# A change to a kernel

A Trainium2 kernel in Tile for eight cores. Each change is traced through the code before it is run; then its result is given, and at the end why.

## The inputs

From the reference program:

~~~python
D_MODEL = 1024
BATCH = 1
SEQ = 2048
DEPTH = 1
CTX_LEN = 256
GRID_W = 64
CHUNK = 128
ROWS_PER_CHUNK = CHUNK // GRID_W
GM_HEADS = 8
GM_HEAD_DIM = 128
GM_WIDTH = GM_HEADS * GM_HEAD_DIM
SSD_HEADS = 16
SSD_HEAD_DIM = 64
SSD_WIDTH = SSD_HEADS * SSD_HEAD_DIM
SSD_STATE = 128
SSD_GROUPS = 2
SSD_HPG = SSD_HEADS // SSD_GROUPS
SSD_CONV = 5
SSD_CHUNK = 128
CONV_CH = SSD_WIDTH + 2 * SSD_GROUPS * SSD_STATE
SSD_IN_WIDTH = SSD_WIDTH + CONV_CH + 2 * SSD_HEADS
MIX_WIDTH = GM_WIDTH + SSD_WIDTH
IN_WIDTH = 2 * GM_WIDTH + SSD_IN_WIDTH
FFN_HIDDEN = -(-8 * D_MODEL // (3 * 256)) * 256
N_MOD = 6
EPS = 1e-6
kernel_name = "hybrid_gmlp_ssd_dit_block"
_first_inputs = setup_float32
_narrow_inputs = setup_float32
~~~

The reference program's inputs, by name, type and shape, before any split over the cores:

~~~text
x: bfloat16 [1, 2048, 1024]
c: bfloat16 [1, 1024]
ctx: bfloat16 [1, 256, 1024]
c_ctx: bfloat16 [1024]
w_ada: bfloat16 [1, 1024, 6144]
b_ada: bfloat16 [1, 6144]
norm1_w: bfloat16 [1, 1024]
w_in: bfloat16 [1, 1024, 4640]
gm_norm_w: bfloat16 [1, 1024]
gm_ws: bfloat16 [1, 8, 128, 128]
gm_bs: bfloat16 [1, 8, 128]
conv_w: bfloat16 [1, 5, 1536]
conv_b: bfloat16 [1, 1536]
ssd_A_log: bfloat16 [1, 2, 16]
ssd_dt_bias: bfloat16 [1, 2, 16]
ssd_D: bfloat16 [1, 16]
ssd_norm_w: bfloat16 [1, 1024]
w_out: bfloat16 [1, 2048, 1024]
norm2_w: bfloat16 [1, 1024]
ffn_w13: bfloat16 [1, 1024, 5632]
ffn_w2: bfloat16 [1, 2816, 1024]
final_norm_w: bfloat16 [1024]
~~~

## The kernel

This version passes the check below. Parts that the changes do not touch are left out, as marked.

~~~python
import concourse.bass as bass
import concourse.tile as tile
from concourse import mybir
from concourse.libnrt import PhysicalAddress, get_dma_mask_from_physical, logical_to_physical_core_id
from concourse.kernels.custom_comms.mesh import tile_mesh_allgather_device, tile_mesh_alltoall_device
F32 = mybir.dt.float32
BF = mybir.dt.bfloat16
I32 = mybir.dt.int32
AF = mybir.ActivationFunctionType
ALU = mybir.AluOpType
AX = mybir.AxisListType
RG = [list(range(8))]
EPS = 1e-6
ds = bass.ds
def input_shard_spec():
    return {}
def kernel(tc, ins, outs):
    nc = tc.nc
    V, S, T, P = nc.vector, nc.scalar, nc.tensor, nc.gpsimd
    out = outs[0]
    x = ins["x"][:, :, :].rearrange("b t d -> (b t) d")
    ctx = ins["ctx"][:, :, :].rearrange("b t d -> (b t) d")
# ... lines 23 to 27 left out
    PEB = (1, 3, 5, 8, 9, 10, 11)
    pid = nc.sync.partition_id()
    pidv = nc.vector.partition_id()
    from contextlib import ExitStack
    with ExitStack() as st, nc.allow_non_contiguous_dma(reason="param slices"):
        const = st.enter_context(tc.tile_pool(name="const", bufs=1))
        wp = st.enter_context(tc.tile_pool(name="wp", bufs=7))
        qp = st.enter_context(tc.tile_pool(name="qp", bufs=1))
        small = st.enter_context(tc.tile_pool(name="small", bufs=2))
        psum = st.enter_context(tc.tile_pool(name="psum", bufs=1, space=bass.MemoryType.PSUM))
        def mm():
            return psum.tile([128, 512], F32, tag="mm", name="mm", bufs=2)
        def pj():
            return psum.tile([128, 512], F32, tag="pj", name="pj", bufs=2)
        def trp(shape, dt=BF, tag="tr"):
            return psum.tile(shape, dt, tag=tag, name="trp", bufs=2 if tag == "op" else 1)
        def yps():
            return psum.tile([128, 512], F32, tag="y", name="yps", bufs=1)
        def ops():
            return psum.tile([128, 512], F32, tag="op", name="ops", bufs=2)
        ssd = st.enter_context(tc.tile_pool(name="ssd", bufs=1))
        def q4(shape, dt, name):
            return qp.tile(shape, dt, tag="q4", name=name, bufs=8)
        def q2(shape, dt, name):
            return qp.tile(shape, dt, tag="q2", name=name, bufs=11)
        def w8(shape, name):
            return wp.tile(shape, BF, tag="w8", name=name)
        def after(later, earlier, sync=False):
            tc.add_manual_dep(later.ins, earlier.ins.name,
                              mybir.DependencyInfo(mybir.DependencyClass.Sync if sync else mybir.DependencyClass.NoSync,
                                                   mybir.DependencyReason.DATA), reason="order")
        def load(dst, src, dep=None, eng=None):
            i = (eng or nc.sync).dma_start(out=dst, in_=src)
            if dep is not None:
                after(i, dep, True)
            return i
        def wload(src, kind, dep=None):
            t = w8([128, 8, 512], kind)
            load(t[:], src, dep=dep)
            return t
        junk = const.tile([1, 4], F32, name="junk")
        def arrived(ap):
            return P.tensor_copy(out=junk[:, 0:1], in_=ap)
        def rows(eng, t, r0, name, n):
            a = ins[name]
            nd = len(a.shape)
            a = a[tuple(slice(None) for _ in range(nd))]
            if nd == 3:
                a = a.rearrange("a b c -> (a b c)")
            elif nd == 2:
                a = a.rearrange("a b -> (a b)")
            eng.dma_start(out=t[r0:r0 + n, :], in_=a.rearrange("(r c) -> r c", c=128))
        def feat_t(xns, kk, tag):
            tp = trp([128, 4, 256], tag=tag)
            for i in range(2):
                for k in range(4):
                    T.transpose(tp[:, k, i * 128:(i + 1) * 128], xns[i][:, (kk * 4 + k) * 128:(kk * 4 + k + 1) * 128], ident[:])
            return tp
        def feat_e(tp, kk, v, dst, off):
            for k in range(4):
                q = kk * 4 + k
                if kk:
                    S.activation(out=dst[:, q, off:off + 256], in_=tp[:, k], func=AF.Identity, scale=scs[:, v, q:q + 1], bias=shs[:, v, q:q + 1])
                else:
                    V.tensor_scalar(out=dst[:, q, off:off + 256], in0=tp[:, k], scalar1=scs[:, v, q:q + 1], scalar2=shs[:, v, q:q + 1], op0=ALU.mult, op1=ALU.add)
        last_r = [None]
        def rstd_of(ms, p=128, order=None):
            w = ms.shape[1]
            r = small.tile([128, 16], F32, tag="rr", name="rr", bufs=3)
            i = S.activation(out=r[0:p, 0:w], in_=ms, func=AF.Ln, bias=epsb[0:p])
            if order is not None:
                after(i, order)
            last_r[0] = S.activation(out=r[0:p, 0:w], in_=r[0:p, 0:w], func=AF.Exp, scale=-0.5)
            return r[0:p, 0:w]
        def rstd_v(ms, fill=()):
            w = ms.shape[1]
            fill = iter(fill)
            t = small.tile([128, 4, 16], F32, tag="rp", name="rp", bufs=3)
# ... lines 106 to 112 left out
            for _ in range(2):
                if w == 1:
                    V.tensor_scalar(out=b, in0=y, scalar1=y, scalar2=xe, op0=ALU.mult, op1=ALU.mult)
                else:
                    V.tensor_tensor(out=a, in0=y, in1=y, op=ALU.mult)
                    next(fill, None)
# ... lines 119 to 125 left out
        def sumsq(src, dst, p=128):
            sq = small.tile([128, 1024], BF, tag="sqj", name="sqj", bufs=1)
            S.activation(out=sq[0:p], in_=src, func=AF.Square, scale=1.0 / 32, accum_out=dst)
        def rms_tok(src):
            ssq = small.tile([128, 1], F32, tag="ssq", name="ssq", bufs=2)
            sumsq(src, ssq[:])
            r = rstd_v(ssq[:])
            xn = small.tile([128, 1024], BF, tag="xn", name="xn", bufs=3)
            V.tensor_scalar(out=xn[:], in0=src, scalar1=r, scalar2=None, op0=ALU.mult)
            return xn
        def conv_tap0(src, w, b):
            acc = small.tile([128, 256], F32, tag="cacc", name="cacc", bufs=3)
            S.activation(out=acc[:], in_=src[:, 0:256], func=AF.Identity, scale=w[:, 0], bias=b)
            return acc
        def conv_taps(acc, src, w):
            for j in range(1, 5):
                V.scalar_tensor_tensor(out=acc[:], in0=src[:, j:j + 256], scalar=w[:, j], in1=acc[:], op0=ALU.mult, op1=ALU.add)
        with tc.manual_schedule():
            S.preload_act_table_set("natural_log_exp_and_others")
            PB = const.tile([128, 128], BF, name="PB")
            PA = const.tile([128, 128], BF, name="PA")
# ... lines 147 to 151 left out
            ones = const.tile([128, 128], BF, name="ones")
            identf = small.tile([128, 128], F32, tag="xn", name="identf", bufs=3)
# ... lines 154 to 156 left out
            ident = const.tile([128, 128], BF, name="ident")
            V.tensor_copy(out=ident[:], in_=identf[:])
            epsb = const.tile([128, 1], F32, name="epsb")
            V.memset(epsb[:], EPS)
            hm = const.tile([128, 8, 4], F32, name="hm")
# ... lines 162 to 164 left out
            wa1 = w8([128, 8, 256], "wa1")
            load(wa1[:], ins["w_ada"][:, :, :].rearrange("o (k p) n -> p (o k) n", p=128)[:, :, ds(pid * 256, 256)])
            xt = []
            for i in range(2):
                t = q2([128, 1024], BF, f"x{i}")
                load(t[:], x[ds(pid * 256 + i * 128, 128), :])
                xt.append(t)
            ba = const.tile([2, 6, 128], BF, name="ba")
            b_ada3 = ins["b_ada"][:, :].rearrange("o (m r c) -> o m r c", m=6, r=8)
            for v in range(2):
                load(ba[v:v + 1, 0:2, :].rearrange("o m c -> o (m c)"), ins["b_ada"][:, ds(pid * 256, 256)])
            load(ba[0:1, 2:6], b_ada3[:, 2:6, ds(pid, 1), :].rearrange("o m r c -> o m (r c)"))
            xh = small.tile([4, 1024], BF, tag="xn", name="xh", bufs=3)
            x3 = x.rearrange("(c t) d -> c t d", c=8)
            load(xh[0:2], x3[ds((pid + 7) % 8, 1), 254:256, :].rearrange("c t d -> (c t) d"))
            load(xh[2:4], x3[ds((pid + 1) % 8, 1), 0:2, :].rearrange("c t d -> (c t) d"))
            wdt = const.tile([128, 8, 32], BF, name="wdt")
            load(wdt[:], w_in[:, :, 4608:4640])
            wx0 = w8([128, 8, 512], "wxx")
            load(wx0[:, :, 0:256], w_in[:, :, 3072:3328])
            bcs = const.tile([128, 80], BF, name="bcs")
# ... lines 186 to 191 left out
            for op, pat, cm in ((ALU.is_ge, 1, -1), (ALU.is_ge, -1, 1), (ALU.is_gt, -1, 1), (ALU.is_gt, 1, -1)):
                m = const.tile([128, 128], BF, name=f"mask{len(masks)}")
# ... lines 194 to 198 left out
            sil = const.tile([128, 2, 8], BF, name="sil")
            den = const.tile([128, 16], F32, name="den")
            V.tensor_scalar(out=den[:], in0=pbt_ps[:, 0:16], scalar1=-80.0, scalar2=None, op0=ALU.max)
            S.activation(out=den[:], in_=den[:], func=AF.Exp, scale=-1.0)
            V.tensor_scalar(out=den[:], in0=den[:], scalar1=1.0, scalar2=None, op0=ALU.add)
            V.reciprocal(out=den[:], in_=den[:])
# ... lines 205 to 207 left out
            PAT = const.tile([128, 80], F32, name="PAT")
# ... lines 209 to 211 left out
            Ab = const.tile([128, 32], F32, name="Ab")
            S.activation(out=Ab[:], in_=bcs[:, 32:64], func=AF.Exp)
            a1 = mm()
            for k in range(8):
                T.matmul(a1[0:2, 0:256], lhsT=sil[:, :, k], rhs=wa1[:, k, :], start=(k == 0), stop=(k == 7))
            a1s = const.tile([2, 256], BF, name="a1s")
# ... lines 218 to 223 left out
            for i in range(2):
                t = q2([128, 1024], BF, f"ct{i}")
                load(t[:], ctx[i * 128:(i + 1) * 128, :])
                ct.append(t)
# ... lines 228 to 235 left out
            ssx = small.tile([128, 2], F32, tag="ssx", name="ssx", bufs=1)
# ... lines 237 to 239 left out
            ssh = small.tile([128, 1], F32, tag="ssq", name="ssh", bufs=2)
# ... lines 241 to 243 left out
            for i in range(2):
                xn = small.tile([128, 1024], BF, tag="xn", name="xn", bufs=3)
                V.tensor_scalar(out=xn[:], in0=xt[i][:], scalar1=rx[:, i:i + 1], scalar2=None, op0=ALU.mult)
                xns.append(xn)
            V.tensor_scalar(out=xh[:], in0=xh[:], scalar1=rh, scalar2=None, op0=ALU.mult)
            mE = []
            for mk in (le, ge):
                t = const.tile([128, 128, 8], BF, name=f"mE{len(mE)}")
                mE.append(t)
            hT = q4([128, 8, 260], BF, "hT")
            m1p = psum.tile([128, 32], BF, tag="mm", name="m1p", bufs=2)
# ... lines 255 to 258 left out
            shs = const.tile([128, 2, 8], F32, name="shs")
            scs = const.tile([128, 2, 8], F32, name="scs")
# ... lines 261 to 264 left out
            hp = psum.tile([128, 8, 4], BF, tag="mm", name="hp", bufs=2)
# ... lines 266 to 269 left out
            ht1 = small.tile([128, 8, 4], F32, tag="ht1", name="ht1", bufs=1)
            hmd = const.tile([128, 1, 4], F32, name="hmd")
# ... lines 272 to 279 left out
            wcx = w8([128, 8, 256], "wcx")
            load(wcx[:, :, 0:128], w_in[:, :, ds(pid * 128 + 3072, 128)])
            load(wcx[:, :, 128:256], w_in[:, :, ds((pid // 4) * 128 + 4096, 128)])
            wa2 = w8([128, 8, 4, 128], "wa2")
            for m in range(4):
                load(wa2[:, :, m], w_ada[:, :, 2 + m, ds(pid, 1), :].rearrange("p k r c -> p k (r c)"))
            wz = [wload(w_in[:, :, 2048 + n * 512:2560 + n * 512], "wz") for n in range(2)]
            wsn = q2([128, 8, 128], BF, "wsn")
            load(wsn[:], ins["gm_ws"][:, :, :, :].rearrange("o h t s -> t (o h) s"))
            bsb = q2([128, 8, 128], BF, "bsb")
            load(bsb[:].rearrange("p h t -> p (h t)"), ins["gm_bs"][:, :, :].rearrange("o h t -> o (h t)").broadcast_to([128, 1024]))
            ssdwb = q2([128, 1024], BF, "ssdwb")
            load(ssdwb[:], ins["ssd_norm_w"][:, :].broadcast_to([128, 1024]))
            def dt_proj(lhs, ps=mm):
                dp = ps()
                for i in range(2):
                    for k in range(8):
                        T.matmul(dp[:, i * 32:(i + 1) * 32], lhsT=lhs(k, i), rhs=wdt[:, k, :], start=(k == 0), stop=(k == 7))
                return dp
            def dt_soft(dp, nm, order=None):
                raw = small.tile([128, 2, 32], F32, tag="raw", name="raw", bufs=1)
                V.tensor_tensor(out=raw[:], in0=dp[:, 0:64].rearrange("p (c h) -> p c h", c=2), in1=bcs[:, None, 0:32].broadcast_to([128, 2, 32]), op=ALU.add)
                na = small.tile([128, 2, 32], F32, tag="na", name="na", bufs=1)
                V.scalar_tensor_tensor(out=na[:], in0=raw[:], scalar=-1.0, in1=raw[:], op0=ALU.mult, op1=ALU.min)
                i = S.activation(out=na[:], in_=na[:], func=AF.Exp)
                if order is not None:
                    after(i, order)
                S.activation(out=na[:], in_=na[:], func=AF.Ln, bias=1.0)
                dt = ssd.tile([128, 2, 32], F32, name=f"dt_{nm}")
                V.scalar_tensor_tensor(out=dt[:], in0=raw[:], scalar=0.0, in1=na[:], op0=ALU.max, op1=ALU.add)
                a = ssd.tile([128, 2, 32], F32, name=f"a_{nm}")
                V.scalar_tensor_tensor(out=a[:], in0=dt[:], scalar=-1.0, in1=Ab[:, None, :].broadcast_to([128, 2, 32]), op0=ALU.mult, op1=ALU.mult)
                ah = ssd.tile([128, 2, 32], BF, name=f"ah_{nm}")
                V.tensor_copy(out=ah[:], in_=a[:])
                al = ssd.tile([128, 2, 32], BF, name=f"al_{nm}")
                V.tensor_tensor(out=al[:], in0=a[:], in1=ah[:], op=ALU.subtract)
                return dt, ah, al
            def dt_decays(dt, ah, al, nm, ps=mm):
                de = ps()
                def acc(col, n, terms):
                    tot = 2 * len(terms)
                    q = 0
                    for (m, c, h0) in terms:
                        for src in (ah, al):
                            T.matmul(de[:, col:col + n], lhsT=m[:], rhs=src[:, c, h0:h0 + n], start=(q == 0), stop=(q == tot - 1))
                            q += 1
                acc(0, 16, [(gt, 0, 0), (ones, 1, 0)])
# ... lines 327 to 340 left out
                dec = ssd.tile([128, n], F32, name=f"dec_{nm}")
                i = S.activation(out=dec[:], in_=de[:, 0:n], func=AF.Exp)
                wc = ssd.tile([128, 2, 32], BF, name=f"wc_{nm}")
                V.tensor_tensor(out=wc[:], in0=dt[:], in1=dec[:, 0:64].rearrange("p (c h) -> p c h", c=2), op=ALU.mult)
                return dec, wc, i
            xbcT = ssd.tile([128, 12, 256], BF, name="xbcT")
            xtok = q4([128, 2, 64, 16], BF, "xtok")
            Btok = ssd.tile([128, 2, 2, 128], BF, name="Btok")
# ... lines 349 to 351 left out
            def gated(i):
                if gate[0] is not None:
                    after(i, gate[0])
                return i
            def weighted(c, wcol, g, name, eng=V):
                xw = ssd.tile([128, 64, 8], BF, tag="xw", name=name, bufs=16)
                i = eng.tensor_tensor(out=xw[:], in0=xtok[:, c, :, g * 8:(g + 1) * 8], in1=wcol[:, None, g * 8:(g + 1) * 8].broadcast_to([128, 64, 8]), op=ALU.mult)
                gated(i)
                return xw
            def weigh(g):
                return [[weighted(c, wc[:, c, d * 16:(d + 1) * 16], g, "xw") for c in range(2)] for d in range(2)]
            def state(g):
                for d in range(2):
                    sp = ops()
                    for c in range(2):
                        T.matmul(sp[:], lhsT=Btok[:, c, g], rhs=xws[g][d][c][:], start=(c == 0), stop=(c == 1))
                    o = sndb[:, 4 * g:4 * g + 4, d * 128:(d + 1) * 128].rearrange("p o (h e) -> p h o e", h=2)
                    i = sp[:].rearrange("p (e o h) -> p h o e", o=4, h=2)
                    for h in range(2):
                        if d == 0:
                            S.copy(out=o[:, h], in_=i[:, h])
                        else:
                            gate[0] = V.tensor_copy(out=o[:, h], in_=i[:, h])
            state_of = {}
            def c_proj(n, b):
                p = (mm, pj)[n % 2]()
                for k in range(8):
                    T.matmul(p[:, 0:260], lhsT=wxx[b // 4][:, k, (b % 4) * 128:(b % 4 + 1) * 128] if b < 8 else wbc[:, k, (b - 8) * 128:(b - 7) * 128], rhs=hT[:, k, :], start=(k == 0), stop=(k == 7))
                state_of[b] = p
                if b in PEB:
                    raw = small.tile([128, 260], BF, tag="craw", name="craw", bufs=2)
                    S.copy(out=raw[:], in_=p[:, 0:260])
                    state_of[b] = raw
                else:
                    acc = conv_tap0(p, convw[:, :, b:b + 1], convb[:, b:b + 1])
                    conv_taps(acc, p, convw[:, :, b:b + 1])
                    state_of[b] = acc
            def c_taps(b):
                if b in PEB:
                    p2 = ops()
                    for j in range(5):
                        T.matmul(p2[:, 0:256], lhsT=diag[PEB.index(b)][:, j], rhs=state_of[b][:, j:j + 256], start=(j == 0), stop=(j == 4))
                    state_of[b] = p2
            def c_silu(b):
                if b in PEB:
                    return S.activation(out=xbcT[:, b], in_=state_of[b][:, 0:256], func=AF.Silu, bias=convb[:, b:b + 1])
                return S.activation(out=xbcT[:, b], in_=state_of[b][:], func=AF.Silu)
            def c_tok(n, b):
                if b >= 10:
                    return
                tp = trp([128, 2, 128], tag=("tr", "y")[n % 2])
                for c in range(2):
                    T.transpose(tp[:, c], xbcT[:, b, c * 128:(c + 1) * 128], ident[:])
                if b < 8:
                    S.copy(out=xtok[:, :, :, 2 * b:2 * b + 2].rearrange("p c e h -> p c h e"), in_=tp[:].rearrange("p c (h e) -> p c h e", h=2))
                else:
                    S.copy(out=Btok[:, :, b - 8, :], in_=tp[:])
            def hstep():
                return [ssd.tile([128, 2, 64], F32, tag=f"Hs{d}", name="Hs", bufs=3) for d in range(2)]
            def cx_proj(i):
                p = (mm, pj)[i]()
                for k in range(8):
                    T.matmul(p[:, 0:256], lhsT=wcx[:, k, i * 128:(i + 1) * 128], rhs=hcT[:, k, :], start=(k == 0), stop=(k == 7))
                pad = ssd.tile([128, 260], F32, tag="pad", name=f"pad{i}", bufs=2)
                V.memset(pad[:, 0:2], 0.0)
                V.memset(pad[:, 258:260], 0.0)
                S.copy(out=pad[:, 2:258], in_=p[:, 0:256])
                state_of["c", i] = (pad, conv_tap0(pad, ccw[:, 0:5, i:i + 1], ccw[:, 5, i:i + 1]))
            def cx_conv():
                for j in range(1, 5):
                    for i in range(2):
                        pad, acc = state_of["c", i]
                        V.scalar_tensor_tensor(out=acc[:], in0=pad[:, j:j + 256], scalar=ccw[:, j, i:i + 1], in1=acc[:], op0=ALU.mult, op1=ALU.add)
            def cx_silu(i):
                cxT = ssd.tile([128, 256], BF, name=f"cxT{i}")
                r = S.activation(out=cxT[:], in_=state_of["c", i][1][:], func=AF.Silu)
                state_of["c", i] = cxT
                return r
            ctok = []
            def cx_tok(i):
                tp = trp([128, 2, 128], tag=("tr", "y")[i])
                for c in range(2):
                    T.transpose(tp[:, c], state_of["c", i][:, c * 128:(c + 1) * 128], ident[:])
                tk = ssd.tile([128, 2, 128], BF, name=f"ctok{i}")
                S.copy(out=tk[:], in_=tp[:])
                ctok.append(tk)
            hcT = q4([128, 8, 256], BF, "hcT")
            ccw = ssd.tile([128, 6, 2], F32, name="ccw")
# ... lines 440 to 443 left out
            for n in range(len(order) + 4):
                if n < len(order):
                    c_proj(n, order[n])
                if n == 1:
                    ssc = small.tile([128, 2], F32, tag="ssc", name="ssc", bufs=1)
# ... lines 449 to 498 left out
        cbm = ssd.tile([128, 2, 4, 128], BF, name="cbm")
        for d, mk in ((0, le), (1, ge)):
            V.tensor_tensor(out=cbm[:, d], in0=cbp[:].rearrange("p (q t) -> p q t", q=4), in1=mk[:, None, :].broadcast_to([128, 4, 128]), op=ALU.mult)
        wl = ssd.tile([128, 2, 16], BF, name="wl")
        V.tensor_tensor(out=wl[:, 0], in0=dt[:, 0, 0:16], in1=dec[:, 96:112], op=ALU.mult)
        V.tensor_tensor(out=wl[:, 1], in0=dt[:, 1, 16:32], in1=dec[:, 112:128], op=ALU.mult)
        dtb = ssd.tile([128, 2, 32], BF, name="dtb")
        V.tensor_copy(out=dtb[:], in_=dt[:])
# ... lines 507 to 510 left out
        V.tensor_copy(out=mE[0][:], in_=le[:].unsqueeze(2).broadcast_to([128, 128, 8]))
        V.tensor_copy(out=mE[1][:], in_=ge[:].unsqueeze(2).broadcast_to([128, 128, 8]))
        ams = {}
        def am_of(c, g):
            for d in range(2):
                t = ssd.tile([128, 128, 8], BF, tag="am", name="am", bufs=6)
                V.tensor_tensor(out=t[:], in0=mE[d][:], in1=ah[:, c, None, d * 16 + g * 8:d * 16 + g * 8 + 8].broadcast_to([128, 128, 8]), op=ALU.mult)
                ams[c, g, d] = t
# ... lines 519 to 525 left out
        a2s = const.tile([1, 2, 128], BF, name="a2s")
# ... lines 527 to 533 left out
        m2s = const.tile([128, 2], BF, name="m2s")
        V.tensor_copy(out=m2s[:], in_=m2[:, 0:2])
        g2 = q4([1, 8, 256], BF, "g2")
        tile_mesh_allgather_device(tc, g2[:], a2s[:].rearrange("p m c -> p (m c)"), "R p f -> S p R f", replica_groups=RG)
        m2r = const.tile([128, 8, 2], BF, name="m2r")
        tile_mesh_allgather_device(tc, m2r[:], m2s[:], "R p f -> S p R f", replica_groups=RG)
        sz = [q2([128, 1024], BF, f"sz{i}") for i in range(2)]
        for n in range(2):
            for i in range(2):
                p = pj()
                for k in range(8):
                    T.matmul(p[:], lhsT=hT[:, k, 2 + i * 128:130 + i * 128], rhs=wz[n][:, k], start=(k == 0), stop=(k == 7))
                silus.append(S.activation(out=sz[i][:, n * 512:(n + 1) * 512], in_=p[:], func=AF.Silu))
        exp_set = S.preload_act_table_set("natural_log_exp_and_others")
        for i in silus:
# ... lines 549 to 552 left out
        PBT = const.tile([128, 32], F32, name="PBT")
        V.tensor_copy(out=PBT[:], in_=pbt2_ps[:, 0:32])
        gmw, n2w = PBT[:, 16:24], PBT[:, 24:32]
        wsT = q2([128, 8, 128], BF, "wsT")
        tp = trp([128, 8, 128], tag="y")
        for h in range(8):
            T.transpose(tp[:, h], wsn[:, h], ident[:])
        V.tensor_copy(out=wsT[:], in_=tp[:])
        with tc.manual_schedule():
            Es = {}
            def G(c, g):
                r = []
                for q in range(2):
                    p = mm()
                    for d, mk in ((0, gt), (1, lt)):
                        T.matmul(p[:], lhsT=mk[:], rhs=ams[c, g, d][:, :, q * 4:q * 4 + 4].rearrange("p t h -> p h t"), start=(d == 0), stop=(d == 1))
                    r.append(p)
                Es[c, g] = r
            def E(c, g):
                t = ssd.tile([128, 8, 128], BF, tag="E", name="E", bufs=4)
                for q in range(2):
                    S.activation(out=t[:, q * 4:q * 4 + 4].rearrange("p h t -> p (h t)"), in_=Es[c, g][q][:], func=AF.Exp)
                Es[c, g] = t
            vps = {}
            def v_proj(i, n):
                p = vps[i, n] = pj()
                for k in range(8):
                    T.matmul(p[:], lhsT=hT[:, k, 2 + i * 128:130 + i * 128], rhs=wv[n][:, k], start=(k == 0), stop=(k == 7))
# ... lines 581 to 588 left out
            cwd = ssd.tile([128, 2, 2, 2], BF, name="cwd")
# ... lines 590 to 592 left out
            for d in range(2):
                sp = ops()
                for c in range(2):
                    cw = small.tile([128, 2, 64], BF, tag="cw", name="cw", bufs=4)
# ... lines 597 to 607 left out
            for s in range(8):
                Hn = hstep() if s < 7 else None
                for d in range(2):
                    c = s if d == 0 else 7 - s
                    P.tensor_copy(out=hsnd[:, c, d * 128:(d + 1) * 128], in_=Hs[d][:].rearrange("p h e -> p (h e)"))
                    if s < 7:
# ... lines 614 to 622 left out
            for q, (c, d) in enumerate(edges):
                t = ssd.tile([128, 16, 64], BF, tag="hx", name="hx", bufs=2)
# ... lines 625 to 630 left out
            vss = small.tile([128, 16], F32, tag="vss", name="vss")
            for i in range(2):
                vg = small.tile([128, 1024], BF, tag="xn", name="vg", bufs=3)
                for n in range(2):
                    if i or n:
                        v_proj(i, n)
                    S.activation(out=vg[:, n * 512:(n + 1) * 512], in_=vps[i, n][:], func=AF.Gelu_apprx_tanh)
                sq = small.tile([128, 1024], BF, tag="sqj", name="vsq", bufs=1)
                for h in range(8):
                    S.activation(out=sq[:, h * 128:(h + 1) * 128], in_=vg[:, h * 128:(h + 1) * 128], func=AF.Square, scale=128 ** -0.5, accum_out=vss[:, i * 8 + h:i * 8 + h + 1])
                vgs.append(vg)
            Ms = {}
            for c in range(2):
                for g in range(2):
                    M = ssd.tile([128, 8, 128], BF, tag="M", name="M", bufs=4)
# ... lines 646 to 649 left out
            mixB = q4([128, 8, 256], BF, "mixB")
            yD = [q2([128, 1024], BF, f"yD{c}") for c in range(2)]
            vn = [q2([128, 8, 128], BF, f"vn{i}") for i in range(2)]
            def u_head(h):
                p = pj()
                for k in range(8):
                    T.matmul(p[:, 0:256], lhsT=wu[h // 4][:, k, (h % 4) * 128:(h % 4 + 1) * 128], rhs=hT[:, k, 2:258], start=(k == 0), stop=(k == 7))
                S.activation(out=mixA[:, h], in_=p[:, 0:256], func=AF.Gelu_apprx_tanh)
            def y_diag(c, g, tag):
                xdt, xD = xwt[c, g]
                p = trp([128, 512], F32, tag)
                T.matmul(p[:].rearrange("p (h e) -> p h e", h=8), lhsT=ident[:], rhs=xD[:].rearrange("p e h -> p h e"), start=True, stop=False, skip_group_check=True)
                for hh in range(8):
                    for d in range(2):
                        T.matmul(p[:, hh * 64:(hh + 1) * 64], lhsT=Ms[c, g][d][:, hh], rhs=xdt[d][:, :, hh], start=False, stop=(hh == 7 and d == 1), skip_group_check=True)
                S.copy(out=yD[c][:, g * 512:(g + 1) * 512], in_=p[:])
            def v_norm(i):
                for h in range(8):
                    S.activation(out=vn[i][:, h], in_=vgs[i][:, h * 128:(h + 1) * 128], func=AF.Identity, scale=rv[:, i * 8 + h:i * 8 + h + 1])
            def edges_of():
                while sps:
                    q, g, sp = sps.pop(0)
                    c, d = edges[q]
                    t = hx[1 - c, d]
                    yield V.tensor_tensor(out=t[:, g * 8:(g + 1) * 8], in0=sp[:].rearrange("p (e h) -> p h e", h=8), in1=t[:, g * 8:(g + 1) * 8], op=ALU.add)
            def edge_mm(q):
                for g in range(2):
                    sp = mm()
                    T.matmul(sp[:], lhsT=Btok[:, edges[q][0], g], rhs=xwl[q, g][:], start=True, stop=True)
                    sps.append((q, g, sp))
            sps = []
            u_head(0)
            y_diag(0, 0, "y")
            u_head(1)
            y_diag(0, 1, "tr")
            u_head(2)
            rv = rstd_v(vss[:])
            v_norm(0)
            y_diag(1, 0, "y")
            edge_mm(1)
            u_head(3)
            y_diag(1, 1, "tr")
            u_head(4)
            v_norm(1)
            for _ in edges_of():
                pass
            edge_mm(0)
            for _ in edges_of():
                pass
            u_head(5)
            ggs, gss = [], []
            yps_ = {}
            def y_off_mm(c, g, tags):
                for d in range(2):
                    p = psum.tile([128, 512], F32, tag=tags[d], name="yo", bufs=2 if tags[d] in ("mm", "pj", "op") else 1)
                    T.matmul(p[:], lhsT=xbcT[:, 10 + g, c * 128:(c + 1) * 128],
                             rhs=hx[c, d][:, g * 8:(g + 1) * 8, :] if (c, d) in hx else hrc[:, g * 4:(g + 1) * 4, d * 128:(d + 1) * 128], start=True, stop=True)
                    yps_[c, g, d] = p
            def y_off(c):
                gg = small.tile([128, 1024], BF, tag="xn", name="gg", bufs=3)
                ggs.append(gg)
                gss.append(small.tile([128, 2], F32, tag="gss", name="gss"))
                yys = {}
                for g in range(2):
                    yd = yD[c][:, g * 512:(g + 1) * 512]
                    for d in range(2):
                        yy = ssd.tile([128, 512], BF, tag="xw", name="yy", bufs=16)
                        o = 160 + 32 * c + 16 * d + 8 * g
                        yield V.tensor_tensor(out=yy[:].rearrange("p (h e) -> p h e", h=8), in0=yps_[c, g, d][:].rearrange("p (h e) -> p h e", h=8),
                                              in1=dec[:, o:o + 8].unsqueeze(2).broadcast_to([128, 8, 64]), op=ALU.mult)
                        if d == 0:
                            P.tensor_tensor(out=yd, in0=yy[:], in1=yd, op=ALU.add)
                        yys[g] = yy
                for g in range(2):
                    sl = slice(g * 512, (g + 1) * 512)
                    yield V.tensor_tensor(out=yys[g][:], in0=yys[g][:], in1=yD[c][:, sl], op=ALU.add)
                    V.tensor_tensor(out=gg[:, sl], in0=yys[g][:], in1=sz[c][:, sl], op=ALU.mult)
                    sq = small.tile([128, 1024], BF, tag="sqj", name="sqj", bufs=1)
                    S.activation(out=sq[:, 0:512], in_=gg[:, sl], func=AF.Square, scale=512 ** -0.5, accum_out=gss[c][:, g:g + 1])
            def mix(h):
                p2 = mm()
                for i in range(2):
                    T.matmul(p2[:, i * 128:(i + 1) * 128], lhsT=vn[i][:, h], rhs=wsT[:, h], start=True, stop=True)
                mx = small.tile([128, 2, 128], BF, tag="mx", name="mx", bufs=2)
                yield V.scalar_tensor_tensor(out=mx[:], in0=p2[:, 0:256].rearrange("p (i t) -> p i t", i=2), scalar=gmw[:, h:h + 1],
                                       in1=bsb[:, None, h, :].broadcast_to([128, 2, 128]), op0=ALU.mult, op1=ALU.add)
                P.tensor_tensor(out=mixA[:, h], in0=mx[:].rearrange("p i t -> p (i t)"), in1=mixA[:, h], op=ALU.mult)
            def g_scale(c, fill=()):
                r = rstd_v(gss[c][:], fill)
                for g in range(2):
                    sl = slice(g * 512, (g + 1) * 512)
                    V.scalar_tensor_tensor(out=ggs[c][:, sl], in0=ggs[c][:, sl], scalar=r[:, g:g + 1], in1=ssdwb[:, sl], op0=ALU.mult, op1=ALU.mult)
            def g_turn(c):
                for g in range(2):
                    tp = trp([128, 4, 128], tag=("tr", "y")[g])
                    for k in range(4):
                        T.transpose(tp[:, k], ggs[c][:, g * 512 + k * 128:g * 512 + (k + 1) * 128], ident[:])
                    S.copy(out=mixB[:, g * 4:g * 4 + 4, c * 128:(c + 1) * 128], in_=tp[:])
            def out_half(i, o, half, ks=range(8)):
                for k in ks:
                    for n in range(2):
                        T.matmul(o[n][:], lhsT=(mixA, mixB)[half][:, k, i * 128:(i + 1) * 128], rhs=wo[half][n][:, k], start=(half == 0 and k == 0), stop=(half == 1 and k == 7))
            gb = q4([128, 2, 1024], BF, "gb")
            def gates(m):
                for n in range(2):
                    p = pj()
                    T.matmul(p[:].rearrange("p (r c) -> p r c", r=4), lhsT=ones[0:1, :], rhs=g2[:, n * 4:(n + 1) * 4, m * 128:m * 128 + 128], start=True, stop=True)
                    S.copy(out=gb[:, m, n * 512:(n + 1) * 512], in_=p[:])
            y_off_mm(0, 0, ("mm", "mm"))
            y_off_mm(0, 1, ("op", "op"))
            y_off_mm(1, 0, ("y", "tr"))
            u_head(6)
            u_head(7)
            y0, y1 = y_off(0), y_off(1)
            for _ in range(4):
                next(y0)
            opt = [[ops(), ops()], None]
            def mix_out():
                for h in range(11):
                    if h < 8:
                        yield from mix(h)
                    if h >= 3:
                        out_half(0, opt[0], 0, (h - 3,))
            mixes = mix_out()
            for _ in range(3):
                next(mixes)
                next(y0, None)
            gates(0)
            next(mixes)
            def fill():
                for _ in range(2):
                    yield next(mixes)
                    yield next(y1)
                yield from mixes
                gates(1)
                y_off_mm(1, 1, ("mm", "mm"))
            g_scale(0, fill())
            opt[1] = [pj(), pj()]
            out_half(1, opt[1], 0)
            for _ in y1:
                pass
            g_turn(0)
            out_half(0, opt[0], 1)
            sh2 = const.tile([128, 8], F32, name="sh2")
            sc2 = const.tile([128, 8], F32, name="sc2")
            g_scale(1)
            V.tensor_copy(out=sh2[:], in_=m2r[:, :, 0])
            V.scalar_tensor_tensor(out=sc2[:], in0=m2r[:, :, 1], scalar=1.0, in1=n2w, op0=ALU.add, op1=ALU.mult)
            g_turn(1)
            out_half(1, opt[1], 1)
        h2T = q4([128, 8, 256], BF, "h2T")
        x1 = []
        for i in range(2):
            t = q4([128, 1024], F32, f"x1_{i}")
            op = opt[i]
            for n in range(2):
                V.tensor_tensor(out=t[:, n * 512:(n + 1) * 512], in0=op[n][:], in1=gb[:, 0, n * 512:(n + 1) * 512], op=ALU.mult)
                V.tensor_tensor(out=t[:, n * 512:(n + 1) * 512], in0=t[:, n * 512:(n + 1) * 512], in1=xt[i][:, n * 512:(n + 1) * 512], op=ALU.add)
            x1.append(t)
            xn = rms_tok(t[:])
            for kk in range(2):
                tp = trp([128, 4, 128], tag=("tr", "y")[kk])
                for k in range(4):
                    T.transpose(tp[:, k], xn[:, (kk * 4 + k) * 128:(kk * 4 + k + 1) * 128], ident[:])
                for k in range(4):
                    q = kk * 4 + k
                    o = h2T[:, q, i * 128:(i + 1) * 128]
                    if kk:
                        S.activation(out=o, in_=tp[:, k], func=AF.Identity, scale=sc2[:, q:q + 1], bias=sh2[:, q:q + 1])
                    else:
                        V.tensor_scalar(out=o, in0=tp[:, k], scalar1=sc2[:, q:q + 1], scalar2=sh2[:, q:q + 1], op0=ALU.mult, op1=ALU.add)
        fnw = q2([128, 1024], BF, "fnw")
        load(fnw[:], ins["final_norm_w"][:].rearrange("(o d) -> o d", o=1).broadcast_to([128, 1024]), None, S)
        act = [q4([128, 8, 256], BF, "act") for _ in range(3)]
        wf = []
        for q in range(11):
            t = w8([128, 8, 2, 256], "wf")
            for half in range(2):
                nc.sync.dma_start(out=t[:, :, half], in_=w13[:, :, half * 2816 + q * 256:half * 2816 + q * 256 + 256])
            wf.append(t)
        w2t = []
        for q in range(6):
            n = min(4, 22 - 4 * q)
            t = w8([128, 4, 1024], "w2")
            nc.sync.dma_start(out=t[:, 0:n, :], in_=w2[:, q * 4:q * 4 + n, :])
            w2t.append(t)
        FIRST = 10
        steps = [(j, i * 128, i * 128 + 128) for i in range(2) for j in range(FIRST)] + [(j, 0, 256) for j in range(FIRST, 22)]
        for q, (j, lo, hi) in enumerate(steps):
            t = wf[j // 2]
            p = ((mm, ops) if lo == 0 and hi == 128 else (mm, pj))[q % 2]()
            for half in range(2):
                for k in range(8):
                    T.matmul(p[:, half * 256:half * 256 + hi - lo], lhsT=t[:, k, half, (j % 2) * 128:(j % 2 + 1) * 128], rhs=h2T[:, k, lo:hi], start=(k == 0), stop=(k == 7))
            sg = small.tile([128, 256], BF, tag="sg", name="sg")
            si = S.activation(out=sg[:, 0:hi - lo], in_=p[:, 0:hi - lo], func=AF.Silu)
            V.tensor_tensor(out=act[j // 8][:, j % 8, lo:hi], in0=p[:, 256:256 + hi - lo], in1=sg[:, 0:hi - lo], op=ALU.mult)
        exp_set3 = S.preload_act_table_set("natural_log_exp_and_others")
        after(exp_set3, si)
        ev0 = [w8([128, 4, 1024], "ev")] + [q4([128, 2, 1024], BF, "ev") for _ in range(2)]
        obs = []
        for i in range(2):
            cuts = [(0, 512, ops), (512, 1024, ops)] if i == 0 else [(0, 512, ops), (512, 768, ops), (768, 1024, mm)]
            x2 = x1[i]
            xf = small.tile([128, 1024], BF, tag="xn", name="xf", bufs=3)
            ob = q2([128, 1024], BF, "ob")
            ssq = small.tile([128, 4], F32, tag="fss", name="fss")
            last = len(cuts) - 1
            for n, (lo, hi, bank) in enumerate(cuts):
                w = hi - lo
                pp = bank()
                for j in range(22):
                    T.matmul(pp[:, 0:w], lhsT=act[j // 8][:, j % 8, i * 128:(i + 1) * 128], rhs=w2t[j // 4][:, j % 4, lo:hi], start=(j == 0), stop=(j == 21))
                sl = slice(lo, hi)
                pg = ssd.tile([128, 512], F32, tag="am", name="pg", bufs=6)
                V.tensor_tensor(out=pg[:, 0:w], in0=pp[:, 0:w], in1=gb[:, 1, sl], op=ALU.mult)
                V.tensor_tensor(out=x2[:, sl], in0=pg[:, 0:w], in1=x2[:, sl], op=ALU.add)
                sq = small.tile([128, 1024], BF, tag="sqj", name="sqj", bufs=1)
                S.activation(out=sq[:, 0:w], in_=x2[:, sl], func=AF.Square, scale=1.0 / 32, accum_out=ssq[:, n:n + 1])
                if n < last:
                    V.tensor_scalar(out=ssq[:, 3:4], in0=ssq[:, n:n + 1], scalar1=ssq[:, 3:4] if n else EPS, scalar2=None, op0=ALU.add)
                V.tensor_tensor(out=xf[:, sl], in0=x2[:, sl], in1=fnw[:, sl], op=ALU.mult)
            bq = ssq[:, last:last + 1]
            li = S.activation(out=bq, in_=bq, func=AF.Ln, bias=ssq[:, 3:4])
            after(li, exp_set3)
            S.activation(out=bq, in_=bq, func=AF.Exp, scale=-0.5)
            V.tensor_scalar(out=ob[:, 0:704], in0=xf[:, 0:704], scalar1=bq, scalar2=None, op0=ALU.mult)
            S.activation(out=ob[:, 704:1024], in_=xf[:, 704:1024], func=AF.Identity, scale=bq)
            obs.append(ob)
        ev1 = [None] + [q2([128, 1024], BF, f"ev{q}") for q in range(1, 8)]
        land = [[ev0[0][:, q, :] if q < 4 else ev0[q // 2 - 1][:, q % 2, :] for q in range(8)], [None] + [e[:] for e in ev1[1:]]]
        shared = [e[:] for e in ev0 + ev1[1:]]
        groups = [[(1, 4), (4, 6), (6, 8)], [(q, q + 1) for q in (1, 2, 4, 5, 6, 3, 7)]]
        outv = out[0].rearrange("(r i p) d -> i p r d", r=8, i=2)
        with tc.collective(replica_groups=RG, shared_outs=shared, sems=10) as cc:
            for arm in tc.SwitchCoreId(engines=[mybir.EngineType.Pool, mybir.EngineType.SP], n=128):
                rank = arm.logical % 8
                base = arm.logical - rank
                phys = [logical_to_physical_core_id(base + q, arm.node_id_4) for q in range(8)]
                masks8 = [get_dma_mask_from_physical(phys[q], phys[0]) for q in range(8)]
                dst = PhysicalAddress.from_phys(phys[0], node_id=arm.node_id_4)
                if not rank:
                    cc.wait_entry_barrier(synchronizes=shared)
                for i in range(2):
                    if not rank:
                        nc.sync.dma_start(out=outv[i][:, 0], in_=obs[i][:])
                    for q, (lo, hi) in enumerate(groups[i]):
                        sem = cc.sems[3 * i + q]
                        if lo <= rank < hi:
                            cc.remote_dma(land[i][rank], obs[i][:], remote_sem=sem, pid=dst.pnc, routing_id=dst.rid, dma_engine_mask=masks8[rank])
                        elif not rank:
                            inc = sum(bin(masks8[r]).count("1") for r in range(lo, hi))
                            if i == 0:
                                e = ev0[0][:, lo:hi, :] if lo < 4 else ev0[lo // 2 - 1][:]
                                cc.wait_inc(sem, inc, acquire=[e])
                                nc.sync.dma_start(out=outv[i][:, lo:hi], in_=e)
                            else:
                                cc.wait_inc(sem, inc, acquire=[ev1[lo][:]])
                                nc.sync.dma_start(out=outv[i][:, lo], in_=ev1[lo][:])
~~~

## The check

Each version is built for the chip and then run in the instruction-level simulator with its race detector on. The run must end, and the outputs must be finite and agree with the reference within bounds. A version can fail by a data race, a semaphore race, a deadlock, NaN or inf, wrong values, a read of memory that it has not written, or a refusal by the build. The simulator fills memory that was never written with NaN and refuses most reads of bytes that still belong to an earlier tile. Tile gives a tile its slot at its first write; tiles of one tag take their slots in the order in which the code first writes them, while other ready work may be reordered; a deadlock over slots is found when the kernel is built. The race detector takes semaphore waits and drains, with what follows from them, as order. Queue order serves between TensorE's matmuls and transposes, except in the row-tile case below; on another engine it does not order a compute instruction's write after an earlier compute instruction's read, whatever the distance. It also counts as data races, when nothing orders them, two engines on one PSUM bank and 32-partition quadrant, reads included; two matmuls from different row tiles of one tiling mode into one bank and quadrant; and two Pool instructions in which different Q7 cores both read or both write the same 16 partitions, the cores being counted from each operand's start partition. A wait on an engine's compute instruction covers its earlier compute instructions. Most reads of SBUF or PSUM bytes last written under another tensor's name are refused, padding included.

## Change 1, to the kernel above

~~~diff
--- before.py
+++ after.py
@@ -848,11 +848,13 @@
         after(exp_set3, si)
         ev0 = [w8([128, 4, 1024], "ev")] + [q4([128, 2, 1024], BF, "ev") for _ in range(2)]
         obs = []
+        HEAD = 768
         for i in range(2):
             cuts = [(0, 512, ops), (512, 1024, ops)] if i == 0 else [(0, 512, ops), (512, 768, ops), (768, 1024, mm)]
             x2 = x1[i]
-            xf = small.tile([128, 1024], BF, tag="xn", name="xf", bufs=3)
-            ob = q2([128, 1024], BF, "ob")
+            of = None if i == 0 else q2([128, 528], F32, "of")
+            ob = of[:].bitcast(BF) if i else q2([128, 1024], BF, "ob")
+            xf = ob if i else small.tile([128, 1024], BF, tag="xn", name="xf", bufs=3)
             ssq = small.tile([128, 4], F32, tag="fss", name="fss")
             last = len(cuts) - 1
             for n, (lo, hi, bank) in enumerate(cuts):
@@ -872,17 +874,22 @@
             bq = ssq[:, last:last + 1]
             li = S.activation(out=bq, in_=bq, func=AF.Ln, bias=ssq[:, 3:4])
             after(li, exp_set3)
-            S.activation(out=bq, in_=bq, func=AF.Exp, scale=-0.5)
-            V.tensor_scalar(out=ob[:, 0:704], in0=xf[:, 0:704], scalar1=bq, scalar2=None, op0=ALU.mult)
-            S.activation(out=ob[:, 704:1024], in_=xf[:, 704:1024], func=AF.Identity, scale=bq)
+            if i == 0:
+                S.activation(out=bq, in_=bq, func=AF.Exp, scale=-0.5)
+                V.tensor_scalar(out=ob[:, 0:704], in0=xf[:, 0:704], scalar1=bq, scalar2=None, op0=ALU.mult)
+                S.activation(out=ob[:, 704:1024], in_=xf[:, 704:1024], func=AF.Identity, scale=bq)
+            else:
+                rstd = of[:, 512:513]
+                S.activation(out=rstd, in_=bq, func=AF.Exp, scale=-0.5)
+                V.tensor_scalar(out=ob[:, HEAD:1024], in0=ob[:, HEAD:1024], scalar1=rstd, scalar2=None, op0=ALU.mult)
             obs.append(ob)
-        ev1 = [None] + [q2([128, 1024], BF, f"ev{q}") for q in range(1, 8)]
+        ev1 = [None] + [q2([128, 528], F32, f"ev{q}") for q in range(1, 8)]
         land = [[ev0[0][:, q, :] if q < 4 else ev0[q // 2 - 1][:, q % 2, :] for q in range(8)], [None] + [e[:] for e in ev1[1:]]]
         shared = [e[:] for e in ev0 + ev1[1:]]
         groups = [[(1, 4), (4, 6), (6, 8)], [(q, q + 1) for q in (1, 2, 4, 5, 6, 3, 7)]]
         outv = out[0].rearrange("(r i p) d -> i p r d", r=8, i=2)
         with tc.collective(replica_groups=RG, shared_outs=shared, sems=10) as cc:
-            for arm in tc.SwitchCoreId(engines=[mybir.EngineType.Pool, mybir.EngineType.SP], n=128):
+            for arm in tc.SwitchCoreId(engines=[mybir.EngineType.Pool, mybir.EngineType.SP, mybir.EngineType.DVE], n=128):
                 rank = arm.logical % 8
                 base = arm.logical - rank
                 phys = [logical_to_physical_core_id(base + q, arm.node_id_4) for q in range(8)]
@@ -892,11 +899,15 @@
                     cc.wait_entry_barrier(synchronizes=shared)
                 for i in range(2):
                     if not rank:
-                        nc.sync.dma_start(out=outv[i][:, 0], in_=obs[i][:])
+                        if i:
+                            V.tensor_scalar(out=obs[1][:, 0:HEAD], in0=obs[1][:, 0:HEAD], scalar1=of[:, 512:513], scalar2=None, op0=ALU.mult)
+                        nc.sync.dma_start(out=outv[i][:, 0], in_=obs[i][:, 0:1024])
                     for q, (lo, hi) in enumerate(groups[i]):
                         sem = cc.sems[3 * i + q]
                         if lo <= rank < hi:
-                            cc.remote_dma(land[i][rank], obs[i][:], remote_sem=sem, pid=dst.pnc, routing_id=dst.rid, dma_engine_mask=masks8[rank])
+                            src, cols = [(obs[0], [(0, 1024)]), (of, [(0, HEAD // 2), (HEAD // 2, 513)])][i]
+                            for c0, c1 in cols:
+                                cc.remote_dma(land[i][rank][:, c0:c1], src[:, c0:c1], remote_sem=sem, pid=dst.pnc, routing_id=dst.rid, dma_engine_mask=masks8[rank])
                         elif not rank:
                             inc = sum(bin(masks8[r]).count("1") for r in range(lo, hi))
                             if i == 0:
@@ -904,5 +915,8 @@
                                 cc.wait_inc(sem, inc, acquire=[e])
                                 nc.sync.dma_start(out=outv[i][:, lo:hi], in_=e)
                             else:
-                                cc.wait_inc(sem, inc, acquire=[ev1[lo][:]])
-                                nc.sync.dma_start(out=outv[i][:, lo], in_=ev1[lo][:])
+                                e = ev1[lo]
+                                cc.wait_inc(sem, 2 * inc, acquire=[e[:, 0:513]])
+                                eb = e[:].bitcast(BF)
+                                V.tensor_scalar(out=eb[:, 0:HEAD], in0=eb[:, 0:HEAD], scalar1=e[:, 512:513], scalar2=None, op0=ALU.mult)
+                                nc.sync.dma_start(out=outv[i][:, lo], in_=eb[:, 0:1024])
~~~

### Trace

1. The hunks in order.
- Hunk 1: adds `HEAD = 768`. For `i == 1` it takes `of`, a q2 tile of [128, 528] F32. `ob` is its BF view, and `xf` is that same view instead of an "xn" tile. For `i == 0`, `xf` and `ob` stay as they were.
- Hunk 2: for `i == 1` Exp writes `of[:, 512:513]`, and Vector scales only columns 768 to 1024 in place. `ev1` tiles become [128, 528] F32. The switch gains `EngineType.DVE`.
- Hunk 3: rank 0 scales its own head. Senders issue two remote DMAs for `i == 1`, over F32 columns 0:384 and 384:513, on one semaphore.
- Hunk 4: rank 0 waits for `2 * inc`, scales the received head in place, and stores 1024 BF columns.

2. Widths. 528 F32 are 2112 bytes, or 1056 BF elements. BF columns 0:1024 are bytes 0 to 2047, which are F32 columns 0:512. Column 512 is bytes 2048 to 2051, just past the BF data. `HEAD // 2 = 384` is byte 1536, which is BF column 768. No BF column straddles the DMA split, and the statistic does not overlap the data.

3. Does q2 still fit? The tag's slot goes from 2048 to 2112 bytes, and with 11 slots the growth is 704 bytes per partition. The total cannot be formed, because many tile declarations are left out. The growth is small. Within the tag the number of tiles is the same: `of` replaces the second `ob`, and there are still seven `ev` tiles.

4. Slot order in q2. The first write of `of` is now the first `xf[:, sl]` multiply in the `i == 1` pass, earlier than the old `ob` write. Tag order is still `fnw`, `ob`, `of`, `ev1..7`, or 1 + 2 + 7 = 10 tiles for 11 slots. Older q2 tiles such as `yD`, `vn`, `sz` and `xt` have their last readers before the final projection, and none of those reads depends on `of`. No slot cycle follows. The "xn" tag loses one tile, which only relaxes it.

5. The `i == 1` pass by hand. The cuts are (0,512), (512,768), (768,1024), and `last = 2`.
- n=0: `V.tensor_tensor(out=xf[:, sl], ...)` writes BF 0:512, and `ssq[:,3] = ssq0 + EPS`.
- n=1: it writes 512:768, and `ssq[:,3] = ssq1 + ssq[:,3]`.
- n=2: it writes 768:1024, and only `ssq[:,2]` is accumulated.

Ln takes `bq` with bias `ssq[:,3:4]`, so the sum is complete, and Exp at -0.5 gives the reciprocal root in `of[:, 512:513]`. Every byte of F32 columns 0:513 has a writer under the name `of`. Columns 513:528 have none; whether anything reads them is followed below.

6. The in-place tail: `V.tensor_scalar(out=ob[:, HEAD:1024], in0=ob[:, HEAD:1024], scalar1=rstd, ...)`. Input and output are the same addresses, not shifted, so the two-port overlap trouble of a partially overlapping copy does not arise: each port rewrites exactly the elements it read. The scalar is an F32 [P,1] operand in SBUF, starting on partition 0 like the tensor. The Trainium skill's Vector page says pipeline drain does not make a same-engine read-after-write safe. Here the multiply that wrote the tail and the Exp that wrote the scalar are both accesses of `of`, which Tile tracks and covers with semaphores. The 4-byte write at 2048 is aligned.

7. Is the arithmetic unchanged? Before, `xf` was rounded to BF, then multiplied by the rstd and rounded again. Now the rounded product sits in `ob` and is multiplied by the same F32 value, for the head on rank 0 and for the tail at the sender. Each element is scaled once: the tail 768:1024 before the switch, the head 0:768 only in the rank 0 arm. Rank 0's own rows use `obs[1]` with `of[:, 512:513]`; a received block uses its own `e[:, 512:513]`, which carries that sender's value. No double scaling and no foreign statistic.

8. DMA operands. For `i == 0`, `src = obs[0]`, one range (0,1024), and land is a [128,1024] BF view. For `i == 1`, `src = of` and `land[1][rank]` is a [128,528] F32 view, so types match and nothing is cast. Ranges 0:384 and 384:513 move 1536 and 516 bytes per partition. Together they send exactly the written 513 columns, so step 5's unwritten columns never travel. Could a BF pair viewed as F32 look like NaN? The exponent comes from the upper BF value, which is finite, so the F32 pattern is finite as well.

9. Semaphore counts. `groups[1]` has seven groups of one rank, on `cc.sems[3]` to `cc.sems[9]`; ten were declared. For rank 1 (q=0) the sender issues two DMAs with `masks8[1]` on `cc.sems[3]`, each adding the mask's popcount; rank 0 waits `2 * inc` with the same popcount. Rank 5 (q=3) uses sem 6, rank 7 (q=6) sem 9. The Trainium skill's DMA page warns that two DMAs sharing a semaphore can satisfy a partial count early. Here the wait is for the full sum of both, so it can pass only when every engine of both has posted. For `i == 0` the loop runs once per sender and `inc` is undoubled, so those counts also agree.

10. Is the receive ordered against the in-place scaling? `cc.wait_inc(sem, 2 * inc, acquire=[e[:, 0:513]])` acquires all landed bytes; the Vector op reads F32 columns 0:384 and 512, inside that range. The store reads `eb[:, 0:1024]`, F32 0:512: the head from Vector, the tail from the acquisition. Both are tracked on the one tile, so the store waits for both. Columns 513:528 are neither acquired nor read.

11. Does the new Vector work inside the switch cause a hang or race? The engine list now names DVE, so Vector branches with the rest. In rank 0 arms the order is the local head scale, then seven waits each followed by a scale. In other arms Vector has nothing. The write to `obs[1][:, 0:768]` occurs only in arms with `rank == 0`, the remote reads of `of` only in the others, so at run time one core never does both. Could Tile make a sender wait on a write in another arm? How arms merge is not printed. Already before the change, arms repeated conflicting accesses, such as acquisitions and stores of `ev1` in each rank 0 arm, though without a DVE writer. This stays a residual doubt about the builder, not a fault seen in the lines.

12. Cross-core cycle: senders wait on nothing of rank 0 beyond the collective's entry protocol, and rank 0 waits only on senders. Rank 0's Vector ops precede none of the senders' needs. The entry barrier covers `shared`, which holds the full widened `ev1` tiles, so early arrivals cannot hit earlier tenants. `outv[i][:, 0]` still gets [128,1024] BF from `obs[1][:, 0:1024]`, and plain SP copies need no cast.

13. Weighing. No certain fault emerged. The riskiest new access is rank 0's in-place scaling of `ev1[lo]` right after two remote DMAs on one semaphore; `cc.wait_inc(sem, 2 * inc, acquire=[e[:, 0:513]])` closes it. What remains is the DVE arm handling and the 704 bytes, neither visible as a failure. The forecast is that the version passes.

Verdict before the run: it passes the check (chance of passing: 77 in 100).

### Result

The version passed the check.

## Why change 1 passed

A near version produced NaN or inf:

~~~text
concourse.bass_interp.WorkerFailure: Worker process crashed during simulation: 3 (exit code 1), 4 (exit code 1), 5 (exit code 1), 6 (exit code 1)
Worker 3 raised bass_rust.NonfiniteError: ob_2535 has 1 nan elements, 0.0030281007751937986%
(The other workers' errors are in this exception's `raised`, and on stderr.)
~~~

From that version to this one (the hunks that bear on the fault; one other is left out):

~~~diff
--- before.py
+++ after.py
@@ -853,5 +853,6 @@
             cuts = [(0, 512, ops), (512, 1024, ops)] if i == 0 else [(0, 512, ops), (512, 768, ops), (768, 1024, mm)]
             x2 = x1[i]
-            ob = q2([128, 1024], BF, "ob") if i == 0 else q2([128, 1056], BF, "ob")
+            of = None if i == 0 else q2([128, 528], F32, "of")
+            ob = of[:].bitcast(BF) if i else q2([128, 1024], BF, "ob")
             xf = ob if i else small.tile([128, 1024], BF, tag="xn", name="xf", bufs=3)
             ssq = small.tile([128, 4], F32, tag="fss", name="fss")
@@ -879,9 +880,9 @@
                 S.activation(out=ob[:, 704:1024], in_=xf[:, 704:1024], func=AF.Identity, scale=bq)
             else:
-                rstd = ob[:, 1024:1026].bitcast(F32)
+                rstd = of[:, 512:513]
                 S.activation(out=rstd, in_=bq, func=AF.Exp, scale=-0.5)
                 V.tensor_scalar(out=ob[:, HEAD:1024], in0=ob[:, HEAD:1024], scalar1=rstd, scalar2=None, op0=ALU.mult)
             obs.append(ob)
-        ev1 = [None] + [q2([128, 1056], BF, f"ev{q}") for q in range(1, 8)]
+        ev1 = [None] + [q2([128, 528], F32, f"ev{q}") for q in range(1, 8)]
         land = [[ev0[0][:, q, :] if q < 4 else ev0[q // 2 - 1][:, q % 2, :] for q in range(8)], [None] + [e[:] for e in ev1[1:]]]
         shared = [e[:] for e in ev0 + ev1[1:]]
@@ -900,11 +901,12 @@
                     if not rank:
                         if i:
-                            V.tensor_scalar(out=obs[1][:, 0:HEAD], in0=obs[1][:, 0:HEAD], scalar1=obs[1][:, 1024:1026].bitcast(F32), scalar2=None, op0=ALU.mult)
+                            V.tensor_scalar(out=obs[1][:, 0:HEAD], in0=obs[1][:, 0:HEAD], scalar1=of[:, 512:513], scalar2=None, op0=ALU.mult)
                         nc.sync.dma_start(out=outv[i][:, 0], in_=obs[i][:, 0:1024])
                     for q, (lo, hi) in enumerate(groups[i]):
                         sem = cc.sems[3 * i + q]
                         if lo <= rank < hi:
-                            for c0, c1 in ([(0, 1024)], [(0, HEAD), (HEAD, 1026)])[i]:
-                                cc.remote_dma(land[i][rank][:, c0:c1], obs[i][:, c0:c1], remote_sem=sem, pid=dst.pnc, routing_id=dst.rid, dma_engine_mask=masks8[rank])
+                            src, cols = [(obs[0], [(0, 1024)]), (of, [(0, HEAD // 2), (HEAD // 2, 513)])][i]
+                            for c0, c1 in cols:
+                                cc.remote_dma(land[i][rank][:, c0:c1], src[:, c0:c1], remote_sem=sem, pid=dst.pnc, routing_id=dst.rid, dma_engine_mask=masks8[rank])
                         elif not rank:
                             inc = sum(bin(masks8[r]).count("1") for r in range(lo, hi))
~~~

The riskiest place is the statistic riding behind the BF data. The near version held it as `ob[:, 1024:1026].bitcast(F32)` and sent it by `remote_dma` through the BF view.

The message counts 1 NaN as 0.0030281007751937986%, hence 33024 elements. That is 128 partitions times 258 columns, exactly the second range `(HEAD, 1026)` with `HEAD = 768`. The message names `ob`, and no other printed access of `ob` is 258 columns wide, so the DMA's source is what was tested. The rstd is finite as F32. Read as two BF values, though, its low 16 bits are arbitrary mantissa bits and can have an all-ones exponent. Whether that happens depends on the data, which fits only workers 3, 4, 5 and 6 being listed.

The passing version makes the tile `q2([128, 528], F32, "of")` and sends `(HEAD // 2, 513)` from `of`: 129 F32 columns. Column 512 is the true F32 statistic. Each other F32 word takes its exponent from its upper BF value, which is finite, so the word is finite. The rule, that a NaN seen on the way fails, comes from the check and the message. The receiver scales through `eb` only after `cc.wait_inc(sem, 2 * inc, acquire=[e[:, 0:513]])` has tied its reads to both DMAs' counts.

On a chip. No chip run of this version is shown, and a pass in the simulator leaves that open.

The trace in hindsight. The forecast was right. Step 8 decided it: it asked whether a BF pair seen as F32 could look like NaN and closed it by the upper value's exponent. It did not consider the reverse view, F32 bytes read as BF, which is what the near version's run shows failing. The counts agree on recounting: 11 times 64 is 704 bytes, 1536 and 516 bytes per partition are sent, and semaphores 3 to 9 serve seven groups. The pass settles, for the simulator, step 3's unformed space total and step 11's doubt about Vector work in switch arms, which rested on how the builder merges arms.

To carry over. When a change packs an F32 value beside BF data for one DMA, check the view in which it is sent: the low half of a finite F32 can be a NaN as BF, while a pair of finite BF values is always finite as F32.
